# A change to a kernel

A Trainium2 kernel in raw Bass. Each change is traced through the code before it is run; then its result is given, and at the end why.

## The inputs

From the reference program:

~~~python
D_MODEL = 1024
BATCH = 1
SEQ = 512
DEPTH = 1
MEM_LEN = 256
CONV_CH = D_MODEL
CONV_K = 31
DIFF_HEADS = D_MODEL // 128
DIFF_HEAD_DIM = 64
DIFF_V_DIM = 2 * DIFF_HEAD_DIM
DIFF_WIDTH = DIFF_HEADS * DIFF_V_DIM
X_HEADS = 4
X_HEAD_DIM = D_MODEL // X_HEADS
X_WIDTH = X_HEADS * X_HEAD_DIM
N_BRANCH = 3
Q_BLOCK = 128
IN_SIZES = (
    2 * CONV_CH,
    CONV_CH,
    DIFF_WIDTH,
    DIFF_WIDTH,
    DIFF_WIDTH,
    DIFF_WIDTH,
    X_WIDTH,
    X_WIDTH,
    N_BRANCH * D_MODEL,
)
IN_COLS = sum(IN_SIZES)
IN_SPLITS = tuple(int(c) for c in np.cumsum(IN_SIZES)[:-1])
MIX_A = D_MODEL // 2
MIX_B = D_MODEL - MIX_A
CHUNK = 128
A_GROUPS = 4
A_GROUP_DIM = MIX_A // A_GROUPS
B_HEAD_DIM = 64
B_HEADS = MIX_B // B_HEAD_DIM
LORA_W = 64
LORA_A = 64
LORA_G = 160
RWKV_COLS = 3 * MIX_B + LORA_W + LORA_A + LORA_G
IN_COLS_2 = 2 * MIX_A + RWKV_COLS
FFN_HIDDEN = ((8 * D_MODEL + 3 * 256 - 1) // (3 * 256)) * 256
ALPHA = (2 * DEPTH) ** 0.25
LN_EPS = 1e-5
def setup_inputs(seed=0):
    out = dict(first_inputs(seed))
    for name, value in second_inputs(seed + 1).items():
        if name != "x":
            out[name + "_2"] = value
    return out
def setup_inputs(seed=0):
    import zlib
    import numpy as np
    out = dict(_drawn_inputs(seed))
    spreads = {}
    factors = {'mem_norm_g': 8.0,
     'conv_dw_b': 7.106,
     'conv_ln_g': 5.176,
     'conv_ln_b': 31.511,
     'diff_qn_g': 4.538,
     'diff_kn_g': 4.833,
     'lambda_q1': 3.237,
     'lambda_q2': 200.0,
     'diff_subln_g': 4.407,
     'x_qn_g': 8.0,
     'x_kn_g': 8.0,
     'emb_ln_b_2': 2.793,
     'b_ada_2': 4.839,
     'sg_ln_g_2': 29.589,
     'sg_ln_b_2': 64.0,
     'b_s_2': 7.138,
     'w_up_2': 8.0,
     'a0_2': 8.0,
     'a_up_2': 3.065,
     'k_k_2': 182.474,
     'k_a_2': 8.0,
     'r_k_2': 3.428,
     'lnx_g_2': 28.423,
     'lnx_b_2': 64.0,
     'ln1_b_2': 2.82,
     'ln2_b_2': 2.905}
    for name, (base, spread) in spreads.items():
        noise = np.random.default_rng([zlib.crc32(name.encode()), seed]).standard_normal(out[name].shape)
        drawn = base * np.exp(spread * noise) if base else spread * noise
        out[name] = __import__('jax').numpy.asarray(drawn.astype(out[name].dtype))
    for name, factor in factors.items():
        out[name] = (out[name] * factor).astype(out[name].dtype)
    return out
~~~

## The kernel

This version passes the check below. Parts that the changes do not touch are left out, as marked.

~~~python
import math
import numpy as np
import concourse.bass as bass
from concourse import mybir
FP32 = mybir.dt.float32
FP32R = mybir.dt.float32r
ACT = mybir.ActivationFunctionType
ALU = mybir.AluOpType
AX = mybir.AxisListType.X
P = 128
D = 1024
S = 512
M = 256
KT = D // P
TT = S // P
MT = M // P
CONV_K = 31
PAD = CONV_K - 1
HEADS = 8
HALF = 64
X_HEADS = 4
X_DIM = D // X_HEADS
# ... lines 23 to 34 left out
RAW, SPLIT = 4, 3
# ... lines 36 to 61 left out
        for pair in range(KT // 2):
# ... lines 63 to 81 left out
    for half in range(2):
# ... lines 83 to 102 left out
    for half in range(2):
# ... lines 104 to 109 left out
    for half in range(2):
# ... lines 111 to 125 left out
    def up(self, *key):
        self.count += self.step
        if self.counting:
            assert key not in self.value, key
            self.value[key] = self.count
        assert self.value[key] == self.count, key
        return self.sem, self.step
    def at(self, *key):
        return self.sem, self.value.get(key, 1) if self.counting else self.value[key]
# ... lines 135 to 139 left out
    def up(self):
        self.count += 1
        return self.sem, 1
# ... lines 143 to 149 left out
    def take(self, engine, signal, *key):
        if self.free is not None:
            engine.wait_ge(*self.free[0].at(*self.free[1]))
        self.free = (signal, key)
        return self.ap
# ... lines 155 to 157 left out
    def take(self, engine, use, signal, *key):
        place = self.places[self.uses % len(self.places)]
        self.uses += 1
        assert self.of.get(use, place.ap) is place.ap, use
        self.of[use] = place.ap
        return place.take(engine, signal, *key)
# ... lines 164 to 174 left out
        self.nc, self.at, self.end = nc, at, end
# ... lines 176 to 184 left out
def view(t):
    return t.bitcast(FP32)
# ... lines 187 to 192 left out
def build(nc, dram, out):
# ... lines 194 to 199 left out
    def signal(name, step=1):
        signals.append(Signal(nc.alloc_semaphore(name), step))
        return signals[-1]
# ... lines 203 to 205 left out
    def ring(aps):
        rings.append(Ring([Place(ap) for ap in aps]))
        return rings[-1]
# ... lines 209 to 233 left out
    conv = here("conv_out", [P, KT, S])
# ... lines 235 to 242 left out
    u_pad = [here(f"conv_in{n}", [P, PAD + S]) for n in range(2)]
# ... lines 244 to 250 left out
    v_x = here.pair("v_x", [P, MT, D])
# ... lines 252 to 313 left out
    hidden += [here.pair(f"hidden{n}", [P, S]) for n in range(19, FT)]
    ln_rows += [here(f"ln_rows{n}", [P, S]) for n in range(2, 4)]
    banks = [nc.alloc_psum_tensor(f"bank{n}", [P, 512], FP32) for n in range(8)]
    bank_places = [Place(bank[:, :]) for bank in banks]
    def bank_ring(numbers):
# ... lines 319 to 324 stand in the diff
    def place_ring(numbers, extra=()):
        rings.append(Ring([places[n] for n in numbers] + [Place(t[:, :]) for t in extra]))
        return rings[-1]
    conv_gate_ring, sq_ring, conv_r_ring = place_ring((0, 1)), place_ring((2, 3, 4)), place_ring((5,))
    silu_ring, norm_ring, norm_ring_q = place_ring((6, 7, 10)), place_ring((8, 9, 0, 1)), place_ring((8, 9))
# ... lines 330 to 340 left out
    def column(name, n=0):
        at = COLUMN_AT[name] + n
        return columns[:, at:at + 1]
# ... lines 344 to 361 left out
    def cut(n, size=P):
        return slice(n * size, (n + 1) * size)
# ... lines 364 to 370 left out
    dve_own = chain("dve_own")
# ... lines 372 to 376 left out
    taken = {"act": signal("taken_act"), "dve": signal("taken_dve")}
    x_loaded = [signal(f"x{t}_loaded", 16) for t in range(TT)]
    mem_loaded = [signal(f"mem{t}_loaded", 16) for t in range(MT)]
    again_loaded = [signal(f"x_again{t}_loaded", 16) for t in range(TT)]
    c_loaded, lam_loaded = signal("c_loaded", 16), signal("lam_loaded", 16)
    ws_loaded, lora_loaded = signal("ws_loaded", 16), signal("lora_loaded", 16)
    rows_loaded = signal("rows_loaded", 16)
    stored = signal("out_stored", 16)
# ... lines 385 to 391 stand in the diff
    y_added, y_hi, y_lo = signal("y_added"), signal("y_hi"), signal("y_lo")
    norm_sq, norm_sum, norm_r = signal("norm_sq"), signal("norm_sum"), signal("norm_r")
    norm_hi, norm_lo = signal("norm_hi"), signal("norm_lo")
    v_hi, v_lo = signal("v_hi"), signal("v_lo")
# ... lines 396 to 416 left out
    def start_pass():
        progress.update(hi=0, lo=0)
# ... lines 419 to 423 left out
    def activate(act, o, i, func, bias=0.0, scale=1.0, accum=None):
        if func in (ACT.Exp, ACT.Ln) and table[0] != LN_EXP:
            act.preload_act_table_set(LN_EXP)
            table[0] = LN_EXP
        elif func not in (ACT.Exp, ACT.Ln, ACT.Copy, ACT.Square, ACT.Identity):
            table[0] = func
        if accum is None:
            return act.activation(o, i, func, bias=bias, scale=scale)
        return act.activation(o, i, func, bias=bias, scale=scale, accum_out=accum)
# ... lines 433 to 437 left out
    def feed_hi(act, count=1):
        for _ in range(count):
# ... lines 440 to 447 left out
            act.activation(parts[n % SPLIT][0][:, :], raw[u % RAW][:, :], ACT.Copy).then_inc(*weight_hi.up(u))
    def lo_ready(u):
        return weight_lo_pool.at(u) if u in by_pool else weight_lo.at(u)
    def split_lo(engine, u, ready):
        hi, lo = parts[turn_of[u] % SPLIT]
        engine.wait_ge(*weight_hi.at(u))
        engine.tensor_tensor(lo[:, :], raw[u % RAW][:, :], view(hi[:, :]), ALU.subtract).then_inc(*ready.up(u))
# ... lines 455 to 485 left out
    def pool_program(pool):
# ... lines 487 to 493 left out
        for n in range(2):
            pool.memset(u_pad[n][:, 0:PAD], 0.0).then_inc(*pool_own.up())
# ... lines 496 to 501 left out
        for t in range(MT):
            pool.dma_start(mem_in[t][:, :], dram["mem"][cut(t), :]).then_inc(*mem_loaded[t].up())
# ... lines 504 to 533 left out
        for half in range(2):
# ... lines 535 to 583 left out
    def feature_unit(pe, label, bank, rhs, width=S, mid=None):
        u = index[label]
        hi, lo = parts[turn_of[u] % SPLIT]
        pe.wait_ge(*lo_ready(u))
        for k in range(KT):
            done = mm3(pe, bank[:, 0:width], (hi[:, cut(k)], lo[:, cut(k)]), (rhs[0][:, k, 0:width], rhs[1][:, k, 0:width]),
# ... lines 590 to 593 left out
    def token_unit(pe, label, pair, out_banks, lhs):
        u = index[(*label, pair)]
        hi, lo = parts[turn_of[u] % SPLIT]
        tiles, last = TILES[label[0]], pair == KT // 2 - 1
        pe.wait_ge(*lo_ready(u))
        for t in range(tiles):
            for j in range(2):
                k = 2 * pair + j
                done = mm3(pe, out_banks[t], (lhs[0][:, k, cut(t)], lhs[1][:, k, cut(t)]),
                           (hi[:, cut(j, 512)], lo[:, cut(j, 512)]), k == 0, k == KT - 1)
            if last:
                done.then_inc(*product.up(*label, "tile", t))
        if not last:
            done.then_inc(*product.up(*label, pair))
    def unit_bank(pe, label):
        return units.take(pe, label, taken[TAKEN_BY[label[0]]], *label)
# ... lines 610 to 617 stand in the diff
            done = pe.transpose(bank[:, cut(t)], tiles[t][:, cut(k)], ident[:, :])
        done.then_inc(*turned.up(what, k))
    def pe_program(pe):
        pe.wait_ge(*consts.at())
        pe_turn_rows(pe, "x", x_in, TT)
        pe.wait_ge(*turned_lo.at("x", KT - 1))
        for n in range(KT):
# ... lines 625 to 632 stand in the diff
                pe_conv_mean(pe, n - 1)
        pe_keys(pe)
        pe.wait_ge(*branch_lo.at("conv", KT - 1))
        for d in range(KT):
# ... lines 637 to 644 left out
    def pe_conv_mean(pe, n):
        bank = stats.take(pe, "mean", conv_centred, KT - 1) if n == 0 else stats["mean"]
        pe.wait_ge(*conv_done.at(n))
        done = pe.matmul(bank, ones_all[:, :], conv[:, n, :], start=n == 0, stop=n == KT - 1)
        if n == KT - 1:
            done.then_inc(*conv_mean.up())
    def pe_conv_squares(pe, n):
        bank = stats.take(pe, "conv_sq", conv_r) if n == 0 else stats["conv_sq"]
        pe.wait_ge(*conv_sq.at(n))
# ... lines 654 to 667 stand in the diff
                pe_conv_mean(pe, KT - 1)
            if 3 <= i < 7:
                pe_conv_squares(pe, 2 * (i - 3))
                pe_conv_squares(pe, 2 * (i - 3) + 1)
# ... lines 672 to 678 stand in the diff
                    key_sum(2 + pair // 2)
    def pe_cross_scores(pe, h, t):
        bank = side.take(pe, ("xs", h, t), expd, "x", h, t)
        if t == 0:
            pe.wait_ge(*norm_lo.at("xq", h, 1))
        for c in range(2):
            done = mm3(pe, bank[:, 0:M], (q_x[h % 2][0][:, c, cut(t)], q_x[h % 2][1][:, c, cut(t)]),
                       (k_x[0][:, 2 * h + c, :], k_x[1][:, 2 * h + c, :]), c == 0, c == 1)
        done.then_inc(*score.up("x", h, t))
    def pe_cross_turn(pe, h, t):
        bank = side.take(pe, ("xt", h, t), p_lo, "x", h, t)
        pe.wait_ge(*mixed.at("x", h, t))
        for j in range(MT):
            done = pe.transpose(bank[:, cut(j)], p_ring["x", h, t][:, cut(j)], ident[:, :])
        done.then_inc(*p_turned.up("x", h, t))
    def pe_cross_value(pe, h, c):
        bank = side.take(pe, ("xo", h, c), o_gated, "x", h, c)
# ... lines 696 to 698 left out
        for j in range(MT):
            done = mm3(pe, bank, (v_x[0][:, j, cols], v_x[1][:, j, cols]), (p_T[0][:, j, :], p_T[1][:, j, :]), j == 0,
                       j == MT - 1)
        done.then_inc(*value.up("x", h, c))
    def pe_cross(pe):
# ... lines 704 to 709 left out
        def query_sum():
            bank = stats.take(pe, ("xq", h), norm_r, "xq", h)
            for c in range(2):
                pe.wait_ge(*norm_sq.at("xq", h, c))
# ... lines 714 to 717 left out
        pe.wait_ge(*norm_lo.at("xk", X_HEADS - 1, 1))
        pe.wait_ge(*v_lo.at("x", 1, MT - 1))
# ... lines 720 to 763 left out
        bank = side.take(pe, ("dt", h, t), p_lo, "d", h, t)
# ... lines 765 to 768 left out
    def pe_diff_value(pe, h):
        bank = side.take(pe, ("do", h), o_normed, h)
        pe.wait_ge(*p_lo.at("d", h, TT - 1))
        if h % 4 == 0:
            pe.wait_ge(*v_lo.at("d", h // 4, TT - 1))
# ... lines 774 to 778 left out
        bank = stats.take(pe, ("do", h), o_r, h)
        pe.wait_ge(*o_sq.at(h))
        pe.matmul(bank, ones_all[:, :], o_ring[h], start=True, stop=True).then_inc(*o_sum.up(h))
    def pe_qk_sum(pe, what, h):
        bank = stats.take(pe, (what, h), norm_r, what, h)
        pe.wait_ge(*norm_sq.at(what, h))
        pe.matmul(bank, ones_head[:, :], norm_ring_d[what, h], start=True, stop=True).then_inc(*norm_sum.up(what, h))
    def pe_differential(pe):
# ... lines 787 to 806 left out
        for h in range(HEADS):
# ... lines 808 to 812 left out
            if h in DV_AT:
                half = DV_AT[h]
                out_banks = [side.take(pe, ("dv", half, t), v_lo, "d", half, t) for t in range(TT)]
# ... lines 816 to 840 left out
    def pe_first_out(pe):
        pe.wait_ge(*y_lo.at(KT - 1))
        for half in range(2):
            places = side if half == 0 else half_places
            out_banks = [places.take(pe, ("w_out", half, t), row_ready, "x1", t, half) for t in range(TT)]
            for pair in range(KT // 2):
                token_unit(pe, ("w_out", half), pair, out_banks, h_T)
    def pe_second_in(pe):
        pe_turn_rows(pe, "emb", x_rows, TT)
        pe.wait_ge(*turned_lo.at("emb", KT - 1))
        for n in range(4):
            feature_unit(pe, ("pu", n), unit_bank(pe, ("pu", n)), h2_T)
        out_banks = [side.take(pe, ("pv", t), sg_gelu, t) for t in range(TT)]
        for pair in range(KT // 2):
# ... lines 855 to 869 left out
        bank = wide.take(pe, ("w", f), act_f, f, "log_w")
        pe.matmul(bank, lora_w[0:HALF, cols], lora_in[0:HALF, :], start=True, stop=True).then_inc(*pe_f.up(f, "w"))
        bank = wide.take(pe, ("a", f), act_f, f, "a")
        pe.matmul(bank, lora_w[HALF:P, cols], lora_in[HALF:P, :], start=True, stop=True).then_inc(*pe_f.up(f, "a"))
        yield
        bank = stats.take(pe, ("kk", f), dve_f, f, "clamped")
# ... lines 876 to 880 left out
        bank = stats.take(pe, ("bonus", f), dve_f, f, "bonus")
# ... lines 882 to 911 left out
        bank = wide.take(pe, ("NT", f, half), dve_c, f, half, "N")
# ... lines 913 to 938 left out
        bank = wide.take(pe, ("LkV", f, half), act_c, f, half, "LkV")
# ... lines 940 to 944 left out
        bank = wide.take(pe, ("GH", f, half), act_c, f, half, "GH")
# ... lines 946 to 982 left out
        bank = wide.take(pe, ("later", f), dve_s, f, "later")
# ... lines 984 to 988 left out
        bank = wide.take(pe, ("mean", f), dve_s, f, "centred")
# ... lines 990 to 992 left out
        bank = wide.take(pe, ("var", f), act_s, f, "r")
# ... lines 994 to 996 left out
        bank = wide.take(pe, ("gate", f), dve_s, f, "y")
# ... lines 998 to 1018 left out
        for half in range(2):
# ... lines 1020 to 1022 left out
    def pe_second_out(pe):
# ... lines 1024 to 1026 left out
        for half in range(2):
            places = side if half == 0 else half_places
            out_banks = [places.take(pe, ("w_out_2", half, t), moved, "mix", t, half) for t in range(TT)]
            for pair in range(KT // 2):
                token_unit(pe, ("w_out_2", half), pair, out_banks, (Mix(0), Mix(1)))
    def pe_ffn(pe):
        pe_turn_rows(pe, "ln1", x_rows, TT)
        pe.wait_ge(*turned_lo.at("ln1", KT - 1))
# ... lines 1035 to 1038 left out
        out_banks = {(t, half): last_places.take(pe, ("ffn", t, half), moved, "ffn", t, half)
                     for t in range(TT) for half in range(2)}
        for n in range(FT):
            u = index["ffn_out", n]
            hi, lo = parts[turn_of[u] % SPLIT]
            pe.wait_ge(*lo_ready(u))
            pe.wait_ge(*hidden_lo.at(n))
            for t in range(TT):
                for half in range(2):
                    done = mm3(pe, out_banks[t, half], (hidden[n][0][:, cut(t)], hidden[n][1][:, cut(t)]),
                               (hi[:, cut(half, 512)], lo[:, cut(half, 512)]), n == 0, n == FT - 1)
# ... lines 1050 to 1053 left out
    def act_root(act, o, i, log, scale, bias, got):
        activate(act, log, i, ACT.Ln, bias=bias, scale=scale).then_inc(*act_own.up())
        act.wait_ge(*act_own.last())
        activate(act, o, log, ACT.Exp, scale=-0.5).then_inc(*got)
    def act_square_rows(act, what, t, source, loaded):
        act.wait_ge(*loaded.at())
        activate(act, junk[:, :], source[:, :], ACT.Square, accum=spot(what, "sq", t)).then_inc(*act_own.up())
        act.wait_ge(*act_own.last())
# ... lines 1062 to 1068 stand in the diff
        activate(act, o, units[label], func).then_inc(*taken["act"].up(*label))
    def act_norm_root(act, what, h, bank, o, size, width=S):
        act.wait_ge(*norm_sum.at(what, h))
        act_root(act, o[:, 0:width], bank[:, 0:width], o[:, 0:width], 1.0 / size, EPS6, norm_r.up(what, h))
    def act_branch_hi(act, name, n, source, step):
        act.wait_ge(*step)
        act.activation(branch[0][:, n, :], source, ACT.Copy).then_inc(*branch_hi.up(name, n))
    def act_program(act):
# ... lines 1077 to 1082 left out
            act_turned(act, "x", h_T[0], "norm_g", k, S)
        for n in range(KT):
            feed_hi(act)
            act_take(act, ("conv_b", n), conv_gate_ring.take(act, n, taken["dve"], "conv_a", n), ACT.Sigmoid)
            feed_hi(act)
# ... lines 1088 to 1102 stand in the diff
        act_differential(act)
        act_first_out(act)
        act_second_in(act)
# ... lines 1106 to 1119 stand in the diff
                act.activation(k_x[0][:, 2 * h + c, :], norm_ring["xk", h, c][:, 0:M], ACT.Copy).then_inc(
                    *norm_hi.up("xk", h, c))
        def centred_squares(n):
            o = sq_ring.take(act, ("conv", n), conv_summed, n)
            act.wait_ge(*conv_centred.at(n))
            act.activation(o, conv[:, n, :], ACT.Square).then_inc(*conv_sq.up(n))
# ... lines 1126 to 1145 left out
        act_root(act, r, stats["conv_sq"], r, 1.0 / D, EPS5, conv_r.up())
        for n in range(KT):
            o = silu_ring.take(act, n, branch_lo, "conv", n)
            act.wait_ge(*conv_normed.at(n))
            activate(act, o, conv[:, n, :], ACT.Silu, bias=column("conv_ln_b", n), scale=column("conv_ln_g", n)).then_inc(
                *conv_silu.up(n))
            if n:
                act_branch_hi(act, "conv", n - 1, silu_ring[n - 1], conv_gated.at(n - 1))
# ... lines 1154 to 1160 left out
        act_branch_hi(act, "conv", KT - 1, silu_ring[KT - 1], conv_gated.at(KT - 1))
        root(3)
        key_hi(3)
        for half in range(2):
# ... lines 1165 to 1171 stand in the diff
            act.wait_ge(*top.at("x", h, t))
            activate(act, o[:, 0:M], side["xs", h, t][:, 0:M], ACT.Exp, bias=spot("x", h % 2, t, "top"),
                     accum=spot("x", h % 2, t, "sum")).then_inc(*expd.up("x", h, t))
        def turns(h, t):
# ... lines 1176 to 1178 left out
            act.activation(p_T[0][:, :, cut(t)], grid(side["xt", h, t][:, 0:M]), ACT.Copy).then_inc(*p_hi.up("x", h, t))
        def squares(h):
            for c in range(2):
                o = norm_ring_q.take(act, ("xq", h, c), norm_lo, "xq", h, c)
                act.wait_ge(*product.at("xq", 2 * h + c))
                act.activation(o, units["xq", 2 * h + c], ACT.Square).then_inc(*norm_sq.up("xq", h, c))
        def query_hi(h):
            for c in range(2):
                if h > 1 and c == 0:
                    act.wait_ge(*score.at("x", h - 2, TT - 1))
                act.wait_ge(*taken["dve"].at("xq", 2 * h + c))
                act.activation(q_x[h % 2][0][:, c, :], norm_ring_q["xq", h, c], ACT.Copy).then_inc(*norm_hi.up("xq", h, c))
# ... lines 1191 to 1244 left out
    def act_differential(act):
# ... lines 1246 to 1252 left out
        def turns(h, t):
# ... lines 1254 to 1256 left out
            act.activation(a_T[0][:, 0:t + 1, cut(t)], grid(side["dt", h, t][:, 0:(t + 1) * P]), ACT.Copy).then_inc(
                *p_hi.up("d", h, t))
        def square(what, h):
            o = norm_ring_d.take(act, (what, h), norm_lo, what, h)
            act.wait_ge(*product.at(what, h))
            act.activation(o, units[what, h], ACT.Square).then_inc(*norm_sq.up(what, h))
        def qk_hi(what, h, pair):
            if h > 1:
                act.wait_ge(*score.at("d", h - 2, TT - 1, 1))
            act.wait_ge(*taken["dve"].at(what, h))
            act.activation(pair[0][:, :], norm_ring_d[what, h], ACT.Copy).then_inc(*norm_hi.up(what, h))
        def o_square(h):
            o = o_ring.take(act, h, o_gated, "d", h)
            act.wait_ge(*value.at("d", h))
            act.activation(o, side["do", h], ACT.Square).then_inc(*o_sq.up(h))
# ... lines 1272 to 1279 left out
        activate(act, lam[:, 2:4], lam[:, 0:2], ACT.Exp).then_inc(*lam_exp.up())
        for h in range(HEADS):
# ... lines 1282 to 1302 left out
            if h in DV_AT:
                half = DV_AT[h]
                feed_hi(act, KT // 2)
                for t in range(TT):
# ... lines 1307 to 1309 left out
                    act.activation(v_d[0][:, t, :], side["dv", half, t], ACT.Copy).then_inc(*v_hi.up("d", half, t))
# ... lines 1311 to 1354 left out
    def act_y_hi(act, d):
        act.wait_ge(*y_added.at(2, d))
        act.activation(h_T[0][:, d, :], y_T[:, d, :], ACT.Copy).then_inc(*y_hi.up(d))
# ... lines 1358 to 1364 left out
    def act_modulated(act, what, hi, n, k):
        full = act_ring.take(act, (what, k), turned_lo, what, k)
        act.wait_ge(*turned.at(what, k))
        activate(act, full, side[what, k], ACT.Identity, bias=fold[:, 2 * n + 1, k:k + 1], scale=fold[:, 2 * n, k:k + 1]).then_inc(
            *act_own.up())
        act.wait_ge(*act_own.last())
        act.activation(hi[:, k, :], full, ACT.Copy).then_inc(*turned_hi.up(what, k))
    def act_second_in(act):
# ... lines 1373 to 1378 left out
        act.activation(w_sp[0][:, :], w_s[:, :], ACT.Copy).then_inc(*wsp_hi.up())
# ... lines 1380 to 1383 left out
        for t in range(TT):
            v = sg_ring.take(act, t, sg_lo, t)
            act.wait_ge(*product.at("pv", 0, "tile", t))
            activate(act, v, side["pv", t], ACT.Gelu_apprx_tanh).then_inc(*sg_gelu.up(t))
        for n in range(15):
# ... lines 1389 to 1391 left out
            act.activation(o[:, 1:1 + S], units["rwkv", n], ACT.Copy).then_inc(*taken["act"].up("rwkv", n))
            if n in (0, 2, 4, 6):
# ... lines 1394 to 1398 left out
                act.activation(v_sg[0][:, :], sg_ring[t], ACT.Copy).then_inc(*sg_hi.up(t))
            if n in (4, 6, 8, 10):
                t = n // 2 - 2
                act.wait_ge(*sg_out.at(t, "gated"))
                act.activation(y_a[0][:, :, cut(t)], grid(s_out_ring[t]), ACT.Copy).then_inc(*ya_hi.up(t))
        act.wait_ge(*shift_done.at(14))
        activate(act, lora_in[0:HALF, :], lora_in[0:HALF, :], ACT.Tanh).then_inc(*lora_ready.up("tanh"))
        activate(act, gd_T[:, :, :], gd_T[:, :, :], ACT.Sigmoid).then_inc(*lora_ready.up("gd"))
    def act_features(act, f):
# ... lines 1408 to 1410 left out
        activate(act, f_logw[:, :], wide["w", f], ACT.Sigmoid, bias=column("w0_2", f)).then_inc(*act_f.up(f, "log_w"))
        act.wait_ge(*pe_f.at(f, "a"))
        activate(act, f_a[:, :], wide["a", f], ACT.Sigmoid, bias=column("a0_2", f)).then_inc(*act_f.up(f, "a"))
        if f:
            act.wait_ge(*pe_f.at(f - 1, "bonus"))
        act.activation(f_sq[:, :], k_T[:, f, :], ACT.Square, scale=column("k_k_2", f)).then_inc(*act_f.up(f, "sq"))
        yield
        act.wait_ge(*dve_f.at(f, "before"))
        activate(act, f_logw[:, :], f_logw[:, :], ACT.Exp).then_inc(*act_f.up(f, "w_before"))
        yield
        act.wait_ge(*dve_f.at(f, "clamped"))
        activate(act, f_sq[:, :], f_sq[:, :], ACT.Ln, scale=2.0 ** LOG2_SHIFT).then_inc(*act_own.up())
        act.wait_ge(*act_own.last())
        activate(act, f_sq[:, :], f_sq[:, :], ACT.Exp, bias=SHIFT, scale=-0.5).then_inc(*act_f.up(f, "kk_r"))
# ... lines 1425 to 1427 left out
        activate(act, f_wall[:, :], f_total[:, :], ACT.Exp).then_inc(*act_f.up(f, "w_all"))
        yield
        act.wait_ge(*dve_f.at(f, "last_w"))
        activate(act, f_wall[:, :], f_total[:, :], ACT.Exp, scale=-1.0).then_inc(*act_f.up(f, "inverse"))
        yield
        act.wait_ge(*dve_f.at(f, "to_end"))
        activate(act, f_wall[:, :], f_wall[:, :], ACT.Exp).then_inc(*act_f.up(f, "end"))
        yield
        yield
        for n in range(4):
# ... lines 1438 to 1440 left out
            act.activation(feature[f % 2][1][n][:, :, :], grid(wide["tok", f, n]), ACT.Copy).then_inc(*act_f.up(f, "tok", n))
            if n % 2:
                yield
    def act_half(act, f, half):
# ... lines 1445 to 1450 left out
        for level in range(1, 6):
            act.wait_ge(*pe_c.at(f, half, "WX", level))
            act.activation(W[:, :, :], grid(wide["WX", f, half, level]), ACT.Copy).then_inc(*act_c.up(f, half, "W", level))
# ... lines 1454 to 1456 left out
        act.activation(LkV, grid(wide["LkV", f, half][:, 0:4 * HALF], HALF), ACT.Copy).then_inc(*act_c.up(f, half, "LkV"))
        yield
        act.wait_ge(*pe_c.at(f, half, "GH"))
        act.activation(X[:, :, :], grid(wide["GH", f, half]), ACT.Copy).then_inc(*act_c.up(f, half, "GH"))
        yield
        act.wait_ge(*pe_c.at(f, half, "QY"))
        act.activation(k_T[:, f, tok2], wide["Yo", f, half][:, 0:2 * P], ACT.Copy).then_inc(*act_c.up(f, half, "y0"))
# ... lines 1464 to 1466 left out
    def act_states(act, f):
# ... lines 1468 to 1473 left out
        act.activation(s_sq[:, :], k_T[:, f, :], ACT.Square).then_inc(*act_s.up(f, "sq"))
# ... lines 1475 to 1479 left out
        act.activation(y_b[:, f, 0, :], k_T[:, f, :], ACT.Copy).then_inc(*yb_hi.up(f))
# ... lines 1481 to 1487 left out
    def act_gate_rows(act, v):
        for half in range(2):
            act.wait_ge(*gate_sum.at(v, half))
            act.activation(gate_tiles[v][half][:, :], units["gate", v, half], ACT.Copy).then_inc(*gate_row.up(v, half))
# ... lines 1492 to 1494 left out
    def act_ffn(act):
# ... lines 1496 to 1499 left out
        for n in range(FT):
# ... lines 1501 to 1504 left out
            act.wait_ge(*taken["dve"].at("ffn_u", n))
            act.activation(hidden[n][0][:, :], gate, ACT.Copy).then_inc(*hidden_hi.up(n))
# ... lines 1507 to 1512 left out
    def fused(dve, o, a, scalar, b, op0, op1):
        return dve.scalar_tensor_tensor(out=o, in0=a, scalar=scalar, in1=b, op0=op0, op1=op1)
    def dve_rest(dve, o, full, hi, step):
        dve.wait_ge(*step)
# ... lines 1517 to 1523 stand in the diff
        dve.tensor_scalar(source[:, :], source[:, :], spot(what, "r", t), None, ALU.mult).then_inc(*row_ready.up(what, t))
    def dve_branch_lo(dve, name, n, source):
        dve_rest(dve, branch[1][:, n, :], source, branch[0][:, n, :], branch_hi.at(name, n)).then_inc(*branch_lo.up(name, n))
    def dve_row_stat(dve, what, t, source, pieces):
        found = spot(ROW_SPOT[what], t, "stats", n=6 * pieces)
# ... lines 1529 to 1536 left out
    def dve_program(dve):
# ... lines 1538 to 1543 left out
        for n in range(KT):
            feed_lo(dve)
            dve.wait_ge(*taken["act"].at("conv_b", n))
            dve.wait_ge(*product.at("conv_a", n))
            mult(dve, u_pad[n % 2][:, PAD:PAD + S], units["conv_a", n], conv_gate_ring[n]).then_inc(*taken["dve"].up("conv_a", n))
            if n == 1:
                for t in range(MT):
                    dve_root_rows(dve, "mem", t, mem_in[t])
            dve_taps(dve, n)
        dve_keys(dve)
        for d in range(KT):
            feed_lo(dve)
            dve.wait_ge(*taken["act"].at("merge", 0, d))
            dve.wait_ge(*product.at("proj", 0, d))
            mult(dve, y_T[:, d, :], units["proj", 0, d], y_T[:, d, :]).then_inc(*taken["dve"].up("proj", 0, d))
        dve_cross(dve)
        dve_differential(dve)
        dve_first_out(dve)
        dve_second_in(dve)
        dve_rwkv(dve)
        dve_second_out(dve)
        dve_ffn(dve)
# ... lines 1566 to 1582 stand in the diff
            if n == 0:
                dve.wait_ge(*conv_mean.at())
            fused(dve, conv[:, n, :], stats["mean"], -1.0 / D, conv[:, n, :], ALU.mult, ALU.add).then_inc(*conv_centred.up(n))
# ... lines 1586 to 1592 stand in the diff
                dve_rest(dve, k_x[1][:, 2 * h + c, :], norm_ring["xk", h, c][:, 0:M], k_x[0][:, 2 * h + c, :],
                         norm_hi.at("xk", h, c)).then_inc(*norm_lo.up("xk", h, c))
        def normed(n):
            mult(dve, conv[:, n, :], conv[:, n, :], conv_r_ring[0]).then_inc(*conv_normed.up(n))
        feed_lo(dve, 2)
# ... lines 1598 to 1612 left out
        for n in range(KT):
# ... lines 1614 to 1617 left out
            if n:
                dve_branch_lo(dve, "conv", n - 1, silu_ring[n - 1])
# ... lines 1620 to 1624 left out
                feed_lo(dve)
        dve_branch_lo(dve, "conv", KT - 1, silu_ring[KT - 1])
        key_full(3)
        key_lo(3)
# ... lines 1629 to 1635 stand in the diff
            dve.wait_ge(*score.at("x", h, t))
            dve.tensor_reduce(spot("x", h % 2, t, "top"), side["xs", h, t][:, 0:M], AX, ALU.max, negate=True).then_inc(
                *top.up("x", h, t))
        def mix(h, t):
            p = p_ring["x", h, t][:, 0:M]
# ... lines 1641 to 1644 left out
        def turns(h, t):
            dve_rest(dve, p_T[1][:, :, cut(t)], grid(side["xt", h, t][:, 0:M]), p_T[0][:, :, cut(t)],
                     p_hi.at("x", h, t)).then_inc(*p_lo.up("x", h, t))
        def query_full(h):
            dve.wait_ge(*norm_r.at("xq", h))
            for c in (1, 0):
                fused(dve, norm_ring_q["xq", h, c], units["xq", 2 * h + c], x_gain[:, c:c + 1], norm_ring_q["xq", h, 0], ALU.mult,
                      ALU.mult).then_inc(*taken["dve"].up("xq", 2 * h + c))
        def query_lo(h):
            for c in range(2):
                dve_rest(dve, q_x[h % 2][1][:, c, :], norm_ring_q["xq", h, c], q_x[h % 2][0][:, c, :],
                         norm_hi.at("xq", h, c)).then_inc(*norm_lo.up("xq", h, c))
        def gate(h, c):
            n = 2 * h + c
            dve.wait_ge(*taken["act"].at("x_gate", n))
            dve.wait_ge(*value.at("x", h, c))
            mult(dve, x_gate_ring[n], side["xo", h, c], x_gate_ring[n]).then_inc(*o_gated.up("x", h, c))
        dve.tensor_scalar(x_gain[:, :], vector_columns("x_qn_g", 2), X_DIM ** -0.5, None, ALU.mult).then_inc(*dve_own.up())
# ... lines 1663 to 1714 left out
    def dve_add_branch(dve, b, d, gates):
        dve.wait_ge(*taken["act"].at("merge", b, d))
        dve.wait_ge(*product.at("proj", b, d))
        mult(dve, gates[d], units["proj", b, d], gates[d]).then_inc(*taken["dve"].up("proj", b, d))
        dve.wait_ge(*taken["dve"].at("proj", b, d))
        dve.tensor_tensor(y_T[:, d, :], y_T[:, d, :], gates[d], ALU.add).then_inc(*y_added.up(b, d))
    def dve_differential(dve):
# ... lines 1722 to 1736 left out
        def mix(h, t):
# ... lines 1738 to 1746 left out
            fused(dve, s0, s1, second, s0, ALU.mult, ALU.add).then_inc(*mixed.up("d", h, t))
# ... lines 1748 to 1750 left out
        def qk_full(what, h, gain):
            dve.wait_ge(*norm_r.at(what, h))
            fused(dve, norm_ring_d[what, h], units[what, h], gain, norm_ring_d[what, h], ALU.mult, ALU.mult).then_inc(
                *taken["dve"].up(what, h))
        def qk_lo(what, h, pair):
            dve_rest(dve, pair[1][:, :], norm_ring_d[what, h], pair[0][:, :], norm_hi.at(what, h)).then_inc(*norm_lo.up(what, h))
        def out_gated(h):
            dve.wait_ge(*o_r.at(h))
            fused(dve, o_ring[h], side["do", h], o_gain, o_ring[h], ALU.mult, ALU.mult).then_inc(*o_normed.up(h))
            dve.wait_ge(*o_normed.at(h))
            dve.wait_ge(*taken["act"].at("d_gate", h))
# ... lines 1762 to 1768 left out
        dve.tensor_scalar(q_gain, column("diff_qn_g"), HALF ** -0.5, None, ALU.mult).then_inc(*dve_own.up())
        dve.tensor_scalar(o_gain, column("diff_subln_g"), 1.0 - LAMBDA_INIT, None, ALU.mult).then_inc(*dve_own.up())
# ... lines 1771 to 1775 left out
        for h in range(HEADS):
# ... lines 1777 to 1797 left out
            if h in DV_AT:
                half = DV_AT[h]
                feed_lo(dve, KT // 2)
                for t in range(TT):
                    dve_rest(dve, v_d[1][:, t, :], side["dv", half, t], v_d[0][:, t, :], v_hi.at("d", half, t)).then_inc(
# ... lines 1803 to 1842 left out
    def dve_y_lo(dve, d):
        dve_rest(dve, h_T[1][:, d, :], y_T[:, d, :], h_T[0][:, d, :], y_hi.at(d)).then_inc(*y_lo.up(d))
    def dve_fold(dve):
# ... lines 1846 to 1850 left out
        for n, (gain, shift, shift_v) in enumerate((("emb_ln_g_2", "emb_ln_b_2", 0), ("ln1_g_2", "ln1_b_2", 3))):
            fused(dve, fold[:, 2 * n, :], mod[:, shift_v + 1, :], 1.0, vector_columns(gain), ALU.add, ALU.mult).then_inc(
                *dve_own.up())
            fused(dve, fold[:, 2 * n + 1, :], mod[:, shift_v + 1, :], 1.0, vector_columns(shift), ALU.add, ALU.mult).then_inc(
# ... lines 1855 to 1879 left out
    def dve_modulated(dve, what, pair, k):
        dve_rest(dve, pair[1][:, k, :], act_ring[what, k], pair[0][:, k, :], turned_hi.at(what, k)).then_inc(
# ... lines 1882 to 1887 left out
    def dve_second_in(dve):
        for k in range(KT):
            dve_modulated(dve, "emb", h2_T, k)
        dve_rest(dve, w_sp[1][:, :], w_s[:, :], w_sp[0][:, :], wsp_hi.at()).then_inc(*wsp_lo.up())
# ... lines 1892 to 1897 left out
        for n in range(15):
            feed_lo(dve)
            p, change = shifted_ring[n], change_ring.take(dve, n, shift_done, n)
            dve.wait_ge(*taken["act"].at("rwkv", n))
# ... lines 1902 to 1907 left out
            fused(dve, target, change, column("mu_shift_2", n), p[:, 1:1 + S], ALU.mult, ALU.add).then_inc(*shift_done.up(n))
            if n in (0, 2, 4, 6):
                dve_spatial(dve, n // 2)
            if n in (3, 5, 7, 9):
# ... lines 1912 to 1914 left out
                dve.tensor_tensor(s, side["sg", t], rows[2][:, :], ALU.add).then_inc(*sg_out.up(t))
                dve.wait_ge(*sg_out.at(t))
                mult(dve, grid(s), grid(s), u_T[:, :, cut(t)]).then_inc(*sg_out.up(t, "gated"))
            if n in (4, 6, 8, 10):
                t = (n - 4) // 2
                dve_rest(dve, y_a[1][:, :, cut(t)], grid(s_out_ring[t]), y_a[0][:, :, cut(t)], ya_hi.at(t)).then_inc(*ya_lo.up(t))
    def dve_spatial(dve, t):
# ... lines 1922 to 1931 left out
        dve_rest(dve, v_sg[1][:, :], v, v_sg[0][:, :], sg_hi.at(t)).then_inc(*sg_lo.up(t))
    def dve_features(dve, f):
# ... lines 1934 to 1941 left out
        dve.tensor_tensor(f_logw[:, :], f_total[:, :], f_logw[:, :], ALU.subtract).then_inc(*dve_f.up(f, "before"))
        yield
        dve.wait_ge(*pe_f.at(f, "kk"))
        dve.tensor_scalar(f_sq[:, :], stats["kk", f], 1e-24, None, ALU.max).then_inc(*dve_f.up(f, "clamped"))
# ... lines 1946 to 1949 left out
        fused(dve, f_kk[:, :], K_f, column("k_k_2", f), f_sq[:, :], ALU.mult, ALU.mult).then_inc(*dve_f.up(f, "kk"))
        dve.wait_ge(*dve_f.at(f, "kk"))
        fused(dve, A_f, f_kk[:, :], -1.0, f_logw[:, :], ALU.mult, ALU.mult).then_inc(*dve_f.up(f, "A"))
        mult(dve, f_kk[:, :], f_kk[:, :], f_a[:, :]).then_inc(*dve_f.up(f, "b"))
        yield
        dve.tensor_scalar(f_a[:, :], f_a[:, :], column("k_a_2", f), one_minus_ka[:, f:f + 1], ALU.mult, ALU.add).then_inc(
# ... lines 1956 to 1959 left out
        fused(dve, f_sq[:, :], R_f, column("r_k_2", f), f_a[:, :], ALU.mult, ALU.mult).then_inc(*dve_f.up(f, "rk"))
# ... lines 1961 to 1982 left out
        mult(dve, V_f, stats["bonus", f], V_f).then_inc(*dve_f.up(f, "bonus"))
# ... lines 1984 to 2072 left out
        for half in range(2):
# ... lines 2074 to 2137 left out
        for half in range(2):
# ... lines 2139 to 2202 left out
        at = COLUMN_AT[name]
# ... lines 2204 to 2231 left out
~~~

## The check

Each version is built for the chip and then run in the instruction-level simulator with its race detector on. The run must end, and the outputs must be finite and agree with the reference within bounds. A version can fail by a data race, a semaphore race, a deadlock, NaN or inf, wrong values, a read of memory that it has not written, or a refusal by the build. The simulator fills memory that was never written with NaN and refuses most reads of bytes that still belong to an earlier tile.

## Change 1, to the kernel above

~~~diff
--- before.py
+++ after.py
@@ -319,6 +319,9 @@
         rings.append(Ring([bank_places[n] for n in numbers]))
         return rings[-1]
     units, stats, side = bank_ring((0, 1, 2)), bank_ring((3,)), bank_ring((4, 5, 6, 7))
+    mem_places, key_places, key_sums = bank_ring((6, 7)), bank_ring((0, 1, 6, 7)), bank_ring((2,))
+    value_places = bank_ring((4, 5, 2, 0))
+    conv_places = ring([bank[:, :] for bank in banks[4:6]])
     wide = bank_ring((0, 1, 2, 4, 5, 6, 7))
     half_places, last_places = bank_ring((0, 1, 2, 3)), bank_ring(range(8))
     places = [Place(t[:, :]) for t in (*scratch, *more)]
@@ -385,7 +388,8 @@
     silu_row_ready = signal("silu_row_ready")
     rooted = signal("row_rooted")
     turned, turned_hi, turned_lo = signal("turned"), signal("turned_hi"), signal("turned_lo")
-    conv_done, conv_mean, conv_centred = signal("conv_done"), signal("conv_mean"), signal("conv_centred")
+    conv_tapped, conv_done = signal("conv_tapped"), signal("conv_done")
+    conv_mean, conv_centred = signal("conv_mean"), signal("conv_centred")
     conv_sq, conv_summed, conv_r = signal("conv_sq"), signal("conv_summed"), signal("conv_r")
     conv_normed, conv_silu, conv_gated = signal("conv_normed"), signal("conv_silu"), signal("conv_gated")
     branch_hi, branch_lo = signal("branch_hi"), signal("branch_lo")
@@ -610,8 +614,10 @@
     def pe_turn_rows(pe, what, tiles, count):
         for k in range(KT):
             pe_turn_rows_at(pe, what, tiles, count, k)
+    def turn_places(what):
+        return mem_places if what == "mem" else side
     def pe_turn_rows_at(pe, what, tiles, count, k):
-        bank = side.take(pe, (what, k), turned_lo, what, k)
+        bank = turn_places(what).take(pe, (what, k), turned_lo, what, k)
         for t in range(count):
             if k == 0:
                 pe.wait_ge(*row_ready.at(what, t))
@@ -625,8 +631,8 @@
             feature_unit(pe, ("conv_b", n), unit_bank(pe, ("conv_b", n)), h_T)
             feature_unit(pe, ("conv_a", n), unit_bank(pe, ("conv_a", n)), h_T)
             feature_unit(pe, ("conv_gate", n), unit_bank(pe, ("conv_gate", n)), h_T)
-            if n in (2, 3):
-                for k in range(4 * (n - 2), 4 * (n - 1)):
+            if 2 <= n < 6:
+                for k in (2 * n - 4, 2 * n - 3):
                     pe_turn_rows_at(pe, "mem", mem_in, MT, k)
             feature_unit(pe, ("merge", 0, n), unit_bank(pe, ("merge", 0, n)), h_T)
             if n:
@@ -654,14 +660,14 @@
         pe.matmul(bank, ones_all[:, :], sq_ring["conv", n], start=n == 0, stop=n == KT - 1).then_inc(*conv_summed.up(n))
     def pe_keys(pe):
         def key_sum(h):
-            bank = (units if h < 2 else stats).take(pe, ("k_sum", h), norm_r, "xk", h)
+            bank = (key_sums if h < 2 else stats).take(pe, ("k_sum", h), norm_r, "xk", h)
             for c in range(2):
                 pe.wait_ge(*norm_sq.at("xk", h, c))
                 done = pe.matmul(bank[:, 0:M], ones_all[:, :], norm_ring["xk", h, c][:, 0:M], start=c == 0, stop=c == 1)
             done.then_inc(*norm_sum.up("xk", h))
         pe.wait_ge(*turned_lo.at("mem", KT - 1))
         for i in range(KT):
-            bank = side.take(pe, ("xk", i), taken["dve"], "xk", i)
+            bank = key_places.take(pe, ("xk", i), taken["dve"], "xk", i)
             feature_unit(pe, ("xk", i), bank, mem_T, M)
             if i == 2:
                 key_sum(0)
@@ -672,7 +678,7 @@
             if i == 5:
                 key_sum(1)
         for half in range(2):
-            out_banks = [units.take(pe, ("xv", half, t), v_lo, "x", half, t) for t in range(MT)]
+            out_banks = [value_places.take(pe, ("xv", half, t), v_lo, "x", half, t) for t in range(MT)]
             for pair in range(KT // 2):
                 token_unit(pe, ("xv", half), pair, out_banks, mem_T)
                 if half == 0 and pair in (0, 2):
@@ -1062,7 +1068,7 @@
         act_root(act, spot(what, "r", t), spot(what, "sq", t), spot(what, "ln", t), 1.0 / D, EPS6, rooted.up(what, t))
     def act_turned(act, what, hi, gain, k, width):
         act.wait_ge(*turned.at(what, k))
-        activate(act, hi[:, k, 0:width], side[what, k][:, 0:width], ACT.Copy, scale=column(gain, k)).then_inc(
+        activate(act, hi[:, k, 0:width], turn_places(what)[what, k][:, 0:width], ACT.Copy, scale=column(gain, k)).then_inc(
             *turned_hi.up(what, k))
     def act_take(act, label, o, func):
         act.wait_ge(*product.at(*label))
@@ -1088,15 +1094,18 @@
             act_take(act, ("conv_gate", n), conv_gates[:, n, :], ACT.Silu)
             feed_hi(act)
             act_take(act, ("merge", 0, n), y_T[:, n, :], ACT.Sigmoid)
+            if n:
+                act_conv_out(act, n - 1)
             feed_hi(act)
             if n == 0:
                 for t in range(MT):
                     act_square_rows(act, "mem", t, mem_in[t], mem_loaded[t])
                 act.wait_ge(*c_loaded.at())
                 activate(act, silu_row[:, :], silu_row[:, :], ACT.Silu).then_inc(*silu_row_ready.up())
-            if n in (2, 3):
-                for k in range(4 * (n - 2), 4 * (n - 1)):
+            if 2 <= n < 6:
+                for k in (2 * n - 4, 2 * n - 3):
                     act_turned(act, "mem", mem_T[0], "mem_norm_g", k, M)
+        act_conv_out(act, KT - 1)
         act_keys(act)
         feed_hi(act, KT)
         act_cross(act)
@@ -1106,14 +1115,17 @@
         act_rwkv(act)
         act_second_out(act)
         act_ffn(act)
+    def act_conv_out(act, n):
+        act.wait_ge(*conv_tapped.at(n))
+        act.activation(conv[:, n, :], conv_places["conv", n], ACT.Copy).then_inc(*conv_done.up(n))
     def act_keys(act):
         def squares(h):
             for c in range(2):
                 o = norm_ring.take(act, ("xk", h, c), norm_lo, "xk", h, c)
                 act.wait_ge(*product.at("xk", 2 * h + c))
-                act.activation(o[:, 0:M], side["xk", 2 * h + c][:, 0:M], ACT.Square).then_inc(*norm_sq.up("xk", h, c))
+                act.activation(o[:, 0:M], key_places["xk", 2 * h + c][:, 0:M], ACT.Square).then_inc(*norm_sq.up("xk", h, c))
         def root(h):
-            act_norm_root(act, "xk", h, (units if h < 2 else stats)["k_sum", h], norm_ring["xk", h, 0], X_DIM, M)
+            act_norm_root(act, "xk", h, (key_sums if h < 2 else stats)["k_sum", h], norm_ring["xk", h, 0], X_DIM, M)
         def key_hi(h):
             for c in range(2):
                 act.wait_ge(*taken["dve"].at("xk", 2 * h + c))
@@ -1165,7 +1177,7 @@
             feed_hi(act, 4 if half else 1)
             for t in range(MT):
                 act.wait_ge(*product.at("xv", half, "tile", t))
-                act.activation(v_x[0][:, t, cut(half, 512)], units["xv", half, t], ACT.Copy).then_inc(*v_hi.up("x", half, t))
+                act.activation(v_x[0][:, t, cut(half, 512)], value_places["xv", half, t], ACT.Copy).then_inc(*v_hi.up("x", half, t))
     def act_cross(act):
         def exps(h, t):
             o = p_ring.take(act, ("x", h, t), p_turned, "x", h, t)
@@ -1517,7 +1529,7 @@
         return dve.tensor_tensor(o, full, view(hi), ALU.subtract)
     def dve_turned(dve, what, pair, gain, k, width):
         dve.wait_ge(*turned_hi.at(what, k))
-        fused(dve, pair[1][:, k, 0:width], side[what, k][:, 0:width], column(gain, k), view(pair[0][:, k, 0:width]), ALU.mult,
+        fused(dve, pair[1][:, k, 0:width], turn_places(what)[what, k][:, 0:width], column(gain, k), view(pair[0][:, k, 0:width]), ALU.mult,
               ALU.subtract).then_inc(*turned_lo.up(what, k))
     def dve_root_rows(dve, what, t, source):
         dve.wait_ge(*rooted.at(what, t))
@@ -1566,17 +1578,20 @@
     def dve_taps(dve, n):
         def weight(j):
             return column("conv_dw", j * KT + n)
-        u, o = u_pad[n % 2], conv[:, n, :]
+        u = u_pad[n % 2]
+        if n == 0:
+            dve.wait_ge(*turned_lo.at("x", KT - 1))
+        o = conv_places.take(dve, ("conv", n), conv_done, n)
         dve.wait_ge(*taken["dve"].at("conv_a", n))
         dve.tensor_scalar(o, u[:, 0:S], weight(0), column("conv_dw_b", n), ALU.mult, ALU.add).then_inc(*dve_own.up())
         for j in range(1, CONV_K):
             dve.wait_ge(*dve_own.last())
             done = fused(dve, o, u[:, j:j + S], weight(j), o, ALU.mult, ALU.add)
-            done.then_inc(*(dve_own.up() if j < CONV_K - 1 else conv_done.up(n)))
+            done.then_inc(*(dve_own.up() if j < CONV_K - 1 else conv_tapped.up(n)))
             if j in (7, 15, 23):
                 feed_lo(dve)
-            if j == 24 and n in (2, 3):
-                for k in range(4 * (n - 2), 4 * (n - 1)):
+            if j == 24 and 2 <= n < 6:
+                for k in (2 * n - 4, 2 * n - 3):
                     dve_turned(dve, "mem", mem_T, "mem_norm_g", k, M)
     def dve_keys(dve):
         def centre(n):
@@ -1586,7 +1601,7 @@
         def key_full(h):
             dve.wait_ge(*norm_r.at("xk", h))
             for c in (1, 0):
-                fused(dve, norm_ring["xk", h, c][:, 0:M], side["xk", 2 * h + c][:, 0:M], column("x_kn_g", c),
+                fused(dve, norm_ring["xk", h, c][:, 0:M], key_places["xk", 2 * h + c][:, 0:M], column("x_kn_g", c),
                       norm_ring["xk", h, 0][:, 0:M], ALU.mult, ALU.mult).then_inc(*taken["dve"].up("xk", 2 * h + c))
         def key_lo(h):
             for c in range(2):
@@ -1629,7 +1644,7 @@
         for half in range(2):
             feed_lo(dve, 4 if half else 1)
             for t in range(MT):
-                dve_rest(dve, v_x[1][:, t, cut(half, 512)], units["xv", half, t], v_x[0][:, t, cut(half, 512)],
+                dve_rest(dve, v_x[1][:, t, cut(half, 512)], value_places["xv", half, t], v_x[0][:, t, cut(half, 512)],
                          v_hi.at("x", half, t)).then_inc(*v_lo.up("x", half, t))
     def dve_cross(dve):
         def tops(h, t):
~~~

### Trace

1. Diff in order.
 - New rings: `mem_places` (banks 6, 7), `key_places` (0, 1, 6, 7), `key_sums` (2) and `value_places` (4, 5, 2, 0) share the `bank_places` objects. `conv_places` makes fresh `Place` objects over banks 4 and 5.
 - Signal `conv_tapped` is new.
 - Row turns of "mem" go to `mem_places`, two k per n for n = 2..5, on PE, ACT and DVE.
 - Key products, key sums and `xv` move rings on all three engines.
 - New `act_conv_out` copies a PSUM bank to `conv[:, n, :]` and raises `conv_done`.
 - `dve_taps` accumulates in PSUM and raises `conv_tapped`.

2. Operand legality of the taps. `tensor_scalar(o, u[...], ...)` reads SBUF and writes fp32 PSUM. `fused(dve, o, u[:, j:j + S], weight(j), o, ...)` has one tensor input in SBUF and one in PSUM. The Trainium skill's PSUM page allows VectorE one PSUM tensor input and 4-byte writes. The bank is [P, 512] FP32 and S = 512, so shapes match. The Copy on ACT is PSUM to SBUF, which is legal and adds no arithmetic.

3. Do the fresh `Place` objects miss the earlier use of banks 4 and 5? The x turns take `side` 4,5,6,7,4,5,6,7, and the last in 4 and 5 are k = 4 and 5. The fresh places have `free` None, so n = 0 and 1 wait for nothing by themselves. The line `dve.wait_ge(*turned_lo.at("x", KT - 1))` covers them: each turned_lo follows turned_hi (ACT's read), which follows turned (PE's write).

4. Taps against the copy. n = 0 uses bank 4, n = 1 bank 5, n = 2 bank 4 again after `conv_done` 0, n = 7 bank 5 after `conv_done` 5. ACT reads n-1 while DVE writes n, always the other bank. ACT waits `conv_tapped`, raised by tap 30; tap 30 waited on tap 29 through `dve_own.last()`. `dve_turned` at j = 24 writes only mem_T, and j = 25 still waits the tap's own step. No conflict on these two banks inside the loop.

5. Who may enter banks 4 and 5 next? `value_places` takes 4 and 5 for `("xv", 0, t)`, and the shared places remember only turned_lo of x 4 and 5. PE, however, has run `pe_conv_mean(pe, KT - 1)` inside the key loop, which executes `pe.wait_ge(*conv_done.at(n))` with n = 7. The count 8 means all eight ACT copies have finished, each behind its DVE taps. So the PE write is ordered even though the ring does not know of it. Cross scores later take `side` with uses = 8, bank 4, behind `v_lo`.

6. SBUF `conv` has a new writer. Every path goes through the ACT copy. The region's earlier owner, if any, is in lines left out.

7. Mem turns. n = 2: k = 0, 1 in banks 6, 7, behind turned_lo x 6 and 7. n = 3: k = 2, 3 behind turned_lo mem 0 and 1, which DVE raises at j = 24 of taps 2. n = 5: k = 6, 7. All three engines use the same formula, and 8 turns are made. PE at n = 3 stops before merge(0, 3) until DVE is past j = 24 of taps 2. DVE needs turned_hi mem 0 and 1, which ACT emits at the end of n = 2 after merge(0, 2); PE had completed that. No cycle.

8. Does `act_conv_out` close a cycle in the loop? ACT at n has passed merge(0, n) and waits taps n-1. With four feeds per n on each side, DVE in taps n-1 has split at most 4n + o units (o its initial lead), while ACT has fed 4n + 3 + o'. Taps n-1 also need `conv_done` n-3, given in ACT's n-2 trip. At n = 2 DVE needs `conv_done` 0; ACT gives it in its n = 1 trip after merge(0, 1), needing only taps 0. PE waits `conv_done` n-1 after issuing merge(0, n), the very product ACT took first. Clear.

9. The last trip is tighter: `act_conv_out(act, KT - 1)` stands before `act_keys`. ACT has fed 32 + o' units, and DVE must make 32 + o feeds by j = 23 of taps 7. This closes if the initial feed of ACT is at least that of DVE. Those counts are in lines left out. ACT's last feed needs a split slot freed by a product at most merge(0, 7) for a lead of 3, which ACT has already taken. Nothing printed contradicts it.

10. Keys. The 32 unit products end with index 29 in bank 2, 30 in bank 0, 31 in bank 1. xk 0 and 1 take banks 0 and 1 behind ACT's takes of conv_gate 7 and merge 7; xk 2 and 3 take 6 and 7 behind turned_lo mem 6 and 7; xk 4..7 wait `taken["dve"]` of xk 0..3. `key_sum(0)` takes bank 2 behind conv_a 7; `key_sum(1)` takes it behind norm_r xk 0, already implied by the wait for xk 4. `root(1)` reads bank 2, and no other use intervenes until `xv` half 1.

11. Values. Half 0 gets banks 4, 5; half 1 gets 2 (behind norm_r xk 1) and 0 (behind taken xk 4). Taken xk 4 needs `key_sum(2)`, issued at pair 0 of half 0, and DVE runs `key_full(3)` before the value loop, so key 2 cannot come later in any workable order. Afterwards `units` has 32 uses, giving bank 2 behind v_lo x 1 0, then bank 0 behind v_lo x 1 1, then bank 1 behind taken xk 5. All come from dve_keys without needing proj.

12. Lookups by name. ACT reads `conv_places["conv", n]`, taken on DVE. PE reads `p_ring` taken on ACT, and ACT reads `units` taken on PE, so cross-engine lookups go both ways already. "emb" and "ln1" still resolve to `side` through `turn_places`, matching `act_modulated`. No reader of a moved bank keeps its old ring in the printed lines.

13. Weighing. No fault follows from the printed lines. The riskiest access is PE's write of `xv` into banks 4 and 5 past the unshared places, closed by `pe.wait_ge(*conv_done.at(n))` at n = 7. What remains open is the feed lead in step 9. The forecast is a pass.

Verdict before the run: it passes the check (chance of passing: 84 in 100).

### Result

The version passed the check. It also gave the right result on a Trainium2 chip.

## Why change 1 passed

A near version deadlocked:

~~~text
DeadlockException: Deadlock detected!
simulate(): machine quiescent with 37 timeline(s) still parked — deadlock:
  core 0 I-274: parked on SemWait { wait: SyncWait { sync_type: semaphore, id: 112, ant_name: Some("weight_lo_pool"), wait_mode: sem_ge_imm, wait_value: Some(12), wait_reg: None }, receive_overhead_ns: 0 }
  core 0 I-3369: parked on SemWait { wait: SyncWait { sync_type: semaphore, id: 135, ant_name: Some("turned_hi"), wait_mode: sem_ge_imm, wait_value: Some(9), wait_reg: None }, receive_overhead_ns: 7 }
[cut]
~~~

From that version to this one (the hunks that bear on the fault; 2 others are left out):

~~~diff
--- before.py
+++ after.py
@@ -320,5 +320,6 @@
         return rings[-1]
     units, stats, side = bank_ring((0, 1, 2)), bank_ring((3,)), bank_ring((4, 5, 6, 7))
-    mem_places, key_places, key_sums = bank_ring((6, 7)), bank_ring((6, 7, 0, 1)), bank_ring((2,))
+    mem_places, key_places, key_sums = bank_ring((6, 7)), bank_ring((0, 1, 6, 7)), bank_ring((2,))
+    value_places = bank_ring((4, 5, 2, 0))
     conv_places = ring([bank[:, :] for bank in banks[4:6]])
     wide = bank_ring((0, 1, 2, 4, 5, 6, 7))
@@ -631,6 +632,6 @@
             feature_unit(pe, ("conv_a", n), unit_bank(pe, ("conv_a", n)), h_T)
             feature_unit(pe, ("conv_gate", n), unit_bank(pe, ("conv_gate", n)), h_T)
-            if n in (2, 3):
-                for k in range(4 * (n - 2), 4 * (n - 1)):
+            if 2 <= n < 6:
+                for k in (2 * n - 4, 2 * n - 3):
                     pe_turn_rows_at(pe, "mem", mem_in, MT, k)
             feature_unit(pe, ("merge", 0, n), unit_bank(pe, ("merge", 0, n)), h_T)
@@ -678,5 +679,5 @@
                 key_sum(1)
         for half in range(2):
-            out_banks = [units.take(pe, ("xv", half, t), v_lo, "x", half, t) for t in range(MT)]
+            out_banks = [value_places.take(pe, ("xv", half, t), v_lo, "x", half, t) for t in range(MT)]
             for pair in range(KT // 2):
                 token_unit(pe, ("xv", half), pair, out_banks, mem_T)
@@ -1102,6 +1103,6 @@
                 act.wait_ge(*c_loaded.at())
                 activate(act, silu_row[:, :], silu_row[:, :], ACT.Silu).then_inc(*silu_row_ready.up())
-            if n in (2, 3):
-                for k in range(4 * (n - 2), 4 * (n - 1)):
+            if 2 <= n < 6:
+                for k in (2 * n - 4, 2 * n - 3):
                     act_turned(act, "mem", mem_T[0], "mem_norm_g", k, M)
         act_conv_out(act, KT - 1)
@@ -1590,6 +1591,6 @@
             if j in (7, 15, 23):
                 feed_lo(dve)
-            if j == 24 and n in (2, 3):
-                for k in range(4 * (n - 2), 4 * (n - 1)):
+            if j == 24 and 2 <= n < 6:
+                for k in (2 * n - 4, 2 * n - 3):
                     dve_turned(dve, "mem", mem_T, "mem_norm_g", k, M)
     def dve_keys(dve):
~~~

The weak point is the two-bank `mem_places` ring, banks 6 and 7. The deciding rule is in the code: `take` makes PE wait for `turned_lo` of the bank's previous user.

The near version turned k = 0..3 at n = 2. For k = 2, PE needs bank 6 again, so it waits for `turned_lo` of mem 0. DVE raises that at `j == 24` of taps 2, after `turned_hi` of mem 0. ACT raises this only after merge(0, 2), which PE issues after its turns. PE, DVE and ACT form a ring. Eight x turns precede, so mem 0 is count 9, which matches `turned_hi` parked at 9. The message names no engine, so that wait is likely DVE's. The `weight_lo_pool` wait at 12 is likely downstream; the message does not say which line waits there, and which units are in `by_pool` is not printed.

`for k in (2 * n - 4, 2 * n - 3):` puts only two turns in a trip. At n = 3, PE waits for mem 0, whose release needs only merge(0, 2), already issued.

A second cycle was likely hidden there (not run). `units` gave `xv` half 0 banks 2 and 0, and bank 0 was held by xk 6, whose release needs `key_sum(3)`, issued later by PE. `value_places` starts with banks 4 and 5. Its bank 0 waits for xk 4, served by `key_sum(2)` in half 0.

The trace in hindsight. Step 7 decided it: it ran the two-bank ring at n = 3 and showed that the release depends on merge(0, 2), already issued. Step 11 closed the other place, bank 0 behind taken xk 4, with `key_sum(2)` issued at pair 0 of half 0. Step 5 rightly found that banks 4 and 5 are protected for `xv` by the `conv_done` wait. Steps 8 and 9 rested on feed counts in left-out lines, step 6 left the earlier owner of `conv` open, and step 11's remark on the order of key 2 was an inference. The pass settles the feed doubt for the simulator's run, and the correct chip result agrees with it.

To carry over. When turns move onto a smaller bank ring, count how many one trip takes before the product the releasing engine waits for. If that exceeds the ring, check that the release does not depend on a product issued later in the same trip.
